# A change to a kernel

A Trainium2 kernel in raw Bass. Each change is traced through the code before it is run; then its result is given, and at the end why.

## The inputs

From the reference program:

~~~python
D_MODEL = 1024
BATCH = 1
SEQ = 256
DEPTH = 2
HEAD_DIM = 64
BRANCH_WIDTH = D_MODEL
N_BRANCH = 3
SSM_INNER = BRANCH_WIDTH
SSM_HEAD_DIM = 64
SSM_HEADS = SSM_INNER // SSM_HEAD_DIM
SSM_GROUPS = 4
SSM_HEADS_PER_GROUP = SSM_HEADS // SSM_GROUPS
SSM_STATE = 128
SSM_CONV_DIM = SSM_INNER + 2 * SSM_GROUPS * SSM_STATE
CONV_WIDTH = 4
SSD_CHUNK = 128
SWA_HEADS = BRANCH_WIDTH // HEAD_DIM
SWA_KV_HEADS = 4
SWA_GROUP = SWA_HEADS // SWA_KV_HEADS
SWA_WINDOW = 128
SWA_BLOCK = 128
FOX_HEADS = BRANCH_WIDTH // HEAD_DIM
FOX_BLOCK = 128
ROPE_THETA = 10000.0
NORM_EPS = 1e-6
IN_SIZES = (SSM_CONV_DIM, SSM_INNER, SSM_HEADS,
            SWA_HEADS * HEAD_DIM, SWA_KV_HEADS * HEAD_DIM, SWA_KV_HEADS * HEAD_DIM, BRANCH_WIDTH,
            FOX_HEADS * HEAD_DIM, FOX_HEADS * HEAD_DIM, FOX_HEADS * HEAD_DIM, FOX_HEADS, BRANCH_WIDTH,
            N_BRANCH * D_MODEL)
N_IN = sum(IN_SIZES)
DEPTH_2 = 1
MEM_LEN = 256
SSM_WIDTH = 512
SSM_GROUP = 16
SSM_STATE_2 = 64
def setup_inputs(seed=0):
    out = dict(first_inputs(seed))
    for name, value in second_inputs(seed + 1).items():
        if name != "x":
            out[name + "_2"] = value
    return out
def setup_inputs(seed=0):
    import zlib
    import numpy as np
    out = dict(_drawn_inputs(seed))
    spreads = {}
    factors = {'sinks': 3.731,
     'g_mem_2': 8.0,
     'lam_re_2': 64.0,
     'log_dt_2': 173.504,
     'c_im_2': 28.816,
     'g_q_2': 26.126,
     'g_k_2': 35.378,
     'g_qm_2': 6.594,
     'g_km_2': 7.961,
     'b_group_2': 52.976,
     'b_expert_2': 36.951,
     'lam_im_2': 8.0,
     'b_re_2': 8.0,
     'b_im_2': 8.0,
     'c_re_2': 8.0,
     'w_glu_2': 4.385,
     'g_ffn_2': 6.909}
    for name, (base, spread) in spreads.items():
        noise = np.random.default_rng([zlib.crc32(name.encode()), seed]).standard_normal(out[name].shape)
        drawn = base * np.exp(spread * noise) if base else spread * noise
        out[name] = __import__('jax').numpy.asarray(drawn.astype(out[name].dtype))
    for name, factor in factors.items():
        out[name] = (out[name] * factor).astype(out[name].dtype)
    return out
~~~

## The kernel

This version passes the check below. Parts that the changes do not touch are left out, as marked.

~~~python
from contextlib import ExitStack
from dataclasses import dataclass
import numpy as np
import concourse.bass as bass
from concourse import mybir
F32 = mybir.dt.float32
F32R = mybir.dt.float32r
BF16 = mybir.dt.bfloat16
I32 = mybir.dt.int32
ALU = mybir.AluOpType
ACT = mybir.ActivationFunctionType
AX = mybir.AxisListType.X
ADD, SUB, MUL, MAX, MIN = ALU.add, ALU.subtract, ALU.mult, ALU.max, ALU.min
P = 128
D = 1024
S = 256
T = S // P
# ... lines 18 to 26 left out
CH = 512
# ... lines 28 to 42 left out
EXP, FF = 32, 512
NGRP, EPG = 4, 8
MORE = 3
BLOCKS = EXP + MORE
PAIRS = (BLOCKS + 1) // 2
UNITS_OF = 12
N_UNITS = UNITS_OF * BLOCKS
# ... lines 50 to 63 left out
    for _ in range(head):
# ... lines 65 to 71 left out
    for _ in main:
        pass
def run(steps):
    for _ in steps:
# ... lines 76 to 79 left out
        for _ in range(pieces):
            next(main)
    for _ in main:
        pass
def idle(n):
    for _ in range(n):
# ... lines 86 to 91 left out
    def __call__(self, sem, by=1):
        self.n[sem.name] = self.n.get(sem.name, 0) + by
        return self.n[sem.name]
class Own:
    def __init__(self, engine, sem):
        self.engine, self.sem, self.n = engine, sem, {}
        self.last = None
    def did(self, inst, sem=None, value=None):
        sem = self.sem if sem is None else sem
        if value is None:
            value = self.n.get(sem.name, 0) + 1
        self.n[sem.name] = value
        inst.then_inc(sem, 1)
        self.last = (sem, value)
    def prev(self):
        sem, value = self.last
        self.engine.wait_ge(sem, value)
class Banks:
    def __init__(self, slots):
        self.slots, self.at = slots, 0
# ... lines 112 to 145 left out
def build(nc, d, out):
    ctx = ExitStack()
    with ctx:
# ... lines 149 to 154 left out
        def sem(name):
            return ctx.enter_context(nc.semaphore(name))
        own_act, own_dve, own_pool = sem("act"), sem("dve"), sem("pool")
        in_ident, in_consts, in_cols, in_rows, in_mem, in_pos = (sem("in_" + n) for n in ("ident", "consts", "cols", "rows", "mem", "pos"))
        in_x = [sem(f"in_x{i}") for i in range(2)]
        in_rows2, in_final, in_glu, in_router, stored = (sem(n) for n in ("in_rows2", "in_final", "in_glu", "in_router", "stored"))
# ... lines 161 to 166 left out
        full = [sem(f"full{i}") for i in range(8)]
        drained = [sem(f"drained{i}") for i in range(8)]
# ... lines 169 to 180 left out
        quarter_scaled, quarter_used, x_final = sem("quarter_scaled"), sem("quarter_used"), sem("x_final")
        in_moe = [sem(f"in_moe{i}") for i in range(6)]
        m_hi, m_lo, m_used = sem("m_hi_made"), sem("m_lo_made"), sem("m_used")
        in_gain, ht_hi_made, ht_lo_made, mask_ready, slots_ready = (sem(n) for n in ("in_gain", "ht_hi_made", "ht_lo_made", "mask_ready", "slots_ready"))
# ... lines 185 to 190 stand in the diff
        h_hi, h_lo = sb("h_hi", KD * S, F32R), sb("h_lo", KD * S, F32R)
        y_hi, y_lo = sb("y_hi", KD * S, F32R), sb("y_lo", KD * S, F32R)
        merged = sb("merged", T * D)
# ... lines 194 to 196 left out
        bias_rows = [sb(f"bias{i}", CH) for i in range(2)]
# ... lines 198 to 200 left out
        scratch = [sb(f"scratch{i}", CH) for i in range(4)]
# ... lines 202 to 205 left out
        selmask = sb("selected_mask", T * S, BF16)
        bank_all = ctx.enter_context(nc.psum_tensor("bank", [P, 8 * CH], F32))
        banks = [bank_all[:, i * CH:(i + 1) * CH] for i in range(8)]
        ident, upto, ones_gt = consts[:, 0:128], consts[:, 128:256], consts[:, 256:512]
# ... lines 210 to 217 left out
        x3, m3 = tok(x_t[:, :]), tok(merged[:, :])
# ... lines 219 to 254 left out
        red_g = stat(T)
        g_gate, g_hot, key_g = stat(T), stat(T * NGRP), stat(T)
        ep = stat(T * EPG)
        by_group = stat(T * EXP)
        top1, top2, hot1, hot2, tot, key_1, key_2 = stat(T), stat(T), stat(T * EPG), stat(T * EPG), stat(T), stat(T), stat(T)
# ... lines 260 to 418 left out
        y_out = [merged[:, i * D:(i + 1) * D] for i in range(2)]
        slots = [over_tile(f"slots{i}", CH, f"scratch{i}")[:, :].rearrange("p (t b s) -> p t b s", t=T, b=2) for i in range(2)]
        router = by_k(R[1][:, 0:KD * (NGRP + EXP)], KD)
        gain_row = R[1][:, D:2 * D]
        place, value = (bias_rows[0][:, 72 * i:72 * i + 72].rearrange("p (t e) -> p t e", t=T) for i in range(2))
        both = bias_rows[0][:, 0:144].rearrange("p (q e) -> p q e", q=2 * T)
        more_hot = bias_rows[0][:, 144:240].rearrange("p (j e) -> p j e", j=MORE)
        chosen, second = (bias_rows[0][:, 240 + 64 * i:304 + 64 * i] for i in range(2))
        count, over, rank = (bias_rows[0][:, 368 + 32 * i:400 + 32 * i] for i in range(3))
        more_e = bias_rows[0][:, 464:467]
        row_f = bias_rows[0][:, 470:472]
        more_i = bias_rows[1][:, 0:MORE].bitcast(I32)
# ... lines 431 to 436 stand in the diff
            return [by_k(a[:, t, :], KD)[:, :, half * 64:(half + 1) * 64] for a in ht], apart(gained[:, t, half * CH:(half + 1) * CH], KD)
        def halves(n):
            hi, lo = w_halves[n % 4]
            _, cols, k = pieces[n]
            return tuple(a[:, 0:k * cols].rearrange("p (k n) -> p k n", k=k) for a in (hi, lo))
        def raw_of(n):
            c = (n % 6) * PK * CH
            _, cols, k = pieces[n]
            return w_raw[:, c:c + k * cols].rearrange("p (k n) -> p k n", k=k)
        acc, used_at, last_pv = {}, {}, {}
# ... lines 447 to 449 left out
        def tensor_program(e):
# ... lines 451 to 454 left out
            def take(ring, key):
                b = ring.turn()
                uses[b] += 1
                if uses[b] > 1:
                    e.wait_ge(drained[b], uses[b] - 1)
                acc[key] = (b, uses[b])
                return b, banks[b]
            def await_drained(key):
                b, n = acc[key]
                e.wait_ge(drained[b], n)
            def transposes(key, blocks, width=4, first=0):
                for g, b0 in enumerate(range(0, len(blocks), width), first):
# ... lines 467 to 469 left out
                    done.then_inc(full[b], 1)
# ... lines 471 to 504 left out
            def dense(chunks):
                for c in chunks:
# ... lines 507 to 510 left out
                    if c.out == "turned":
# ... lines 512 to 515 left out
                        done.then_inc(full[b], 1)
# ... lines 517 to 519 left out
                    if c.whole:
                        mine = []
                        for i in range(T * c.n_k // PK):
# ... lines 523 to 531 left out
                            if k0 + PK == c.n_k:
                                done.then_inc(full[b], 1)
# ... lines 534 to 547 left out
                    for k0 in range(0, c.n_k, c.pk):
# ... lines 549 to 552 left out
                        for t, (b, bank) in enumerate(got):
# ... lines 554 to 557 left out
                            if ends:
                                done.then_inc(full[b], 1)
# ... lines 560 to 564 left out
            def attention(tag, units, heads, dv, keys_of, products, rest, v_of, p_buf, pT_buf):
                per_bank = min(CH // dv, heads)
                filled = {}
                for i in range(len(units) + 2):
                    if i < len(units):
# ... lines 570 to 572 left out
                        last = [products(h0 + j, t, got[j][1][:, 0:keys], not rest) for j in range(2)]
                        for added in rest:
                            last = [added(h0 + j, t, got[j][1][:, 0:keys]) for j in range(2)]
                        for j in range(2):
                            last[j].then_inc(full[got[j][0]], 1)
                    if 1 <= i <= len(units):
# ... lines 579 to 586 left out
                        done.then_inc(full[b], 1)
                    if i >= 2:
# ... lines 589 to 592 left out
                        for j in range(2):
# ... lines 594 to 605 left out
                            if filled[g] == per_bank:
                                done.then_inc(full[b], 1)
                    yield
            def mamba(l):
                for half in range(2):
                    await_drained((((f"xbc{half}", l), 1), 1))
                    transposes(("raw", l, half), blocks_of(xbc[half], KD))
                    if half == 0:
# ... lines 614 to 617 left out
                        done.then_inc(full[b], 1)
# ... lines 619 to 628 left out
                e.matmul(bank[:, 16:32], upto, adt[:, 1, :], start=True, stop=True).then_inc(full[b], 1)
# ... lines 630 to 632 left out
                for g in range(0, GROUPS, 2):
# ... lines 634 to 636 left out
                    done.then_inc(full[b], 1)
                yield
                for t in range(T):
# ... lines 640 to 642 left out
                    done.then_inc(full[b], 1)
                yield
                todo = [(t, g) for t in range(T) for g in range(GROUPS)]
                for n in range(len(todo) + 1):
                    if n < len(todo):
# ... lines 648 to 652 left out
                        done.then_inc(full[b], 1)
                    if n >= 1:
# ... lines 655 to 664 left out
                        done.then_inc(full[b], 1)
# ... lines 666 to 688 left out
            def forget(l):
# ... lines 690 to 697 left out
                done.then_inc(full[b], 1)
# ... lines 699 to 745 left out
            def sparse():
# ... lines 747 to 751 left out
                for t in range(T):
                    for par in range(2):
# ... lines 754 to 757 left out
                        done.then_inc(full[b], 1)
# ... lines 759 to 778 left out
            def ssm():
# ... lines 780 to 782 left out
                def inputs(u):
                    k, j2 = divmod(u, 2)
                    e.wait_ge(in_b[k % 2], 32 * (k // 2 + 1))
                    for w in range(2):
# ... lines 787 to 789 left out
                        done.then_inc(full[b], 1)
                def outputs(k):
# ... lines 792 to 798 left out
                    done.then_inc(full[b], 1)
# ... lines 800 to 812 left out
                for k in range(0, 4, 2):
# ... lines 814 to 817 left out
                    done.then_inc(full[b], 1)
# ... lines 819 to 823 left out
            def route_quarter(q):
# ... lines 825 to 831 left out
                if q == 3:
                    done.then_inc(full[b], 1)
# ... lines 834 to 844 left out
            def moe():
                gate_up, down, turned, chosen_banks, misc = Banks([0, 1]), Banks([2, 3]), Banks([4]), Banks([5, 6]), Banks([7])
# ... lines 847 to 856 left out
                e.matmul(bank[:, 2 * EXP:3 * EXP], ones, m1, start=False, stop=True).then_inc(full[b], 1)
                def select(q, f, ring=chosen_banks):
# ... lines 859 to 864 left out
                    done.then_inc(full[b], 1)
                def rows_of(q):
# ... lines 867 to 871 left out
                    done.then_inc(full[b], 1)
                def turn_hidden(x):
# ... lines 874 to 877 left out
                    done.then_inc(full[b], 1)
# ... lines 879 to 886 left out
                for x in range(BLOCKS + 1):
                    for i in range(units_in(x)):
# ... lines 889 to 899 left out
                        if i == units_in(x) - 4 and x:
                            await_drained(("hid", x - 1))
                            got = [take(down, ("down", x - 1, n)) for n in range(2)]
                        e.wait_ge(m_lo, u + 1)
                        hi, lo = unit_halves(u)
                        if x < BLOCKS and i < 8:
# ... lines 906 to 914 left out
                        done.then_inc(m_used, 1)
# ... lines 916 to 918 left out
                            if f == 0:
                                e.wait_ge(slots_ready, q + 1)
                            select(q, f)
                        if x % 2 and i == 11 and q < PAIRS:
# ... lines 923 to 928 stand in the diff
                e.wait_ge(masks_made, 1)
                weave(dense(L[l]["mamba"]), mamba(l), n_pieces(L[l]["mamba"]), MAMBA)
                weave(dense(L[l]["window"]), window(l), n_pieces(L[l]["window"]), WINDOW)
                weave(dense(L[l]["forget"]), forget(l), n_pieces(L[l]["forget"]), FORGET)
                if l < LAYERS - 1:
                    weave(dense(L[l]["last"]), next_norm(l + 1), n_pieces(L[l]["last"]), NEXT)
                else:
                    weave(dense(L[l]["last"]), prepare(), n_pieces(L[l]["last"]), PREPARE)
# ... lines 937 to 943 left out
            weave(dense(e2["last"]), bridge(), n_pieces(e2["last"]), BRIDGE)
# ... lines 945 to 953 left out
        def vector_program(v):
# ... lines 955 to 957 left out
            def await_full(key):
                b, n = acc[key]
                v.wait_ge(full[b], n)
                return b, n, banks[b]
            def await_drained(key):
                b, n = acc[key]
                v.wait_ge(drained[b], n)
            def tt(out_, a, b, op, sem=None, value=None):
                o.did(v.tensor_tensor(out_, a, b, op), sem, value)
            def ts(out_, a, s1, s2, op0, op1=None, sem=None, value=None):
                o.did(v.tensor_scalar(out_, a, s1, s2, op0) if op1 is None else v.tensor_scalar(out_, a, s1, s2, op0, op1), sem, value)
            def stt(out_, a, s1, b, op0, op1, sem=None, value=None):
                o.did(v.scalar_tensor_tensor(out_, a, s1, b, op0, op1), sem, value)
# ... lines 971 to 994 left out
            def split_half(s, half):
                for j in range(T):
# ... lines 997 to 1000 left out
                    tt(by_k(scratch[2 + j][:, :], 4), by_k(bank[:, :], 4), bc(small_cols[:, s.col0 + 4 * half:s.col0 + 4 * half + 4], P), MUL, drained[b], n)
# ... lines 1002 to 1017 left out
            def do_split(s):
# ... lines 1019 to 1025 left out
                if s.col0 is None:
                    for g, (hi, lo), k in groups:
                        b, n, bank = await_full(("split", s.tag, g))
                        v.wait_ge(half_made, nx(half_made))
                        tt(lo, by_k(bank[:, 0:w * P], w), hi.bitcast(F32), SUB, drained[b], n)
                    return
                for g in range(len(groups) + 1):
                    if g < len(groups):
# ... lines 1034 to 1037 left out
                        tt(by_k(scratch[2 + g % 2][:, 0:w * P], w), by_k(bank[:, 0:w * P], w), bc(small_cols[:, s.col0 + k:s.col0 + k + w], P), MUL, drained[b], n)
# ... lines 1039 to 1042 left out
            def evict(c, tiles):
                for t in tiles if c.out != "turned" else ():
                    if c.out == "silu":
# ... lines 1046 to 1049 left out
                        stt(c.dst(t), e_t[:, 0:c.n], 1.0, bank[:, 0:c.n], ADD, MUL, drained[b], n)
                    elif c.out == "branch" and c.whole:
# ... lines 1052 to 1054 left out
                        if c.first:
                            stt(c.dst(t), g, 1.0, bank[:, :], ADD, MUL, drained[b], n)
                        else:
                            stt(g, g, 1.0, bank[:, :], ADD, MUL, drained[b], n)
                            o.prev()
                            tt(c.dst(t), c.dst(t), g, ADD, merged_ready)
                    elif c.out == "branch":
                        await_drained(((c.name[0], "gate", c.name[2]), t))
                        b, n, bank = await_full((c.name, t))
                        if c.first:
                            stt(c.dst(t), scratch[2 + t][:, :], 1.0, bank[:, :], ADD, MUL, drained[b], n)
                        else:
                            stt(scratch[2 + t][:, :], scratch[2 + t][:, :], 1.0, bank[:, :], ADD, MUL, drained[b], n)
                            o.prev()
                            tt(c.dst(t), c.dst(t), scratch[2 + t][:, :], ADD, merged_ready)
                    elif c.out == "residual":
# ... lines 1071 to 1073 left out
                        else:
                            stt(c.dst(t), bank[:, :], 0.5, c.dst(t), MUL, ADD, drained[b], n)
# ... lines 1076 to 1114 left out
            def mamba(l):
# ... lines 1116 to 1160 left out
                for t in range(T):
                    b, n, bank = await_full(("cb", l, t))
                    tt(cb[:, t, :, :], bank[:, :].rearrange("p (g l) -> p g l", g=GROUPS), causal01.unsqueeze(1).to_broadcast([P, GROUPS, P]), MUL, drained[b], n)
# ... lines 1164 to 1296 left out
            def forget(l):
                v.wait_ge(cum_made, l + 1)
                b, n, bank = await_full(("cum", l))
                for r0 in (32, 96):
                    lo = cum[r0:r0 + 32, :]
                    stt(lo, bank[r0:r0 + 32, 0:S], -1.0, lo.bitcast(F32), MUL, SUB, *((drained[b], n) if r0 == 96 else ()))
# ... lines 1303 to 1400 left out
            def sparse():
# ... lines 1402 to 1438 left out
                for t in range(T):
# ... lines 1440 to 1461 left out
                    for _ in range(TOPK // 8):
                        o.did(v.max(top, isc))
                        o.prev()
                        o.did(v.match_replace(isc, top, isc, STRUCK))
                        o.prev()
                    ts(isc, isc, STRUCK, None, ALU.is_equal)
# ... lines 1468 to 1473 stand in the diff
            def memory():
                ts(g_qm, g_qm, 128 ** -0.5, None, MUL)
                o.prev()
# ... lines 1477 to 1491 left out
                for i, (x_, gain) in enumerate(sides):
                    tt(heads(x_), heads(x_), of(r, i).unsqueeze(3).to_broadcast([P, T, 4, 128]), MUL)
                for i, (x_, gain) in enumerate(sides):
                    o.prev()
                    tt(heads(x_), heads(x_), gain.unsqueeze(1).unsqueeze(1).to_broadcast([P, T, 4, 128]), MUL, heads_ready)
# ... lines 1497 to 1499 left out
            def ssm():
# ... lines 1501 to 1538 left out
                def skip(k):
                    b, n, bank = await_full(("ys", k))
                    dcol = small_cols[:, COLS2["d_skip"] + k:COLS2["d_skip"] + k + 1]
                    stt(ysT[:, k, :], uT[:, k, :], dcol, bank[:, 0:S], MUL, ADD, drained[b], n)
# ... lines 1543 to 1603 left out
            def route():
# ... lines 1605 to 1611 left out
                for t in range(T):
                    stt(lg3[:, t, :], lv[:, t, 0:NGRP], r[:, t:t + 1], b_grp, MUL, ADD)
                    stt(le3[:, t, :], lv[:, t, NGRP:NGRP + EXP], r[:, t:t + 1], b_exp, MUL, ADD, *((drained[b], n) if t == T - 1 else ()))
# ... lines 1615 to 1644 left out
            def route_more():
# ... lines 1646 to 1655 left out
                narrow = scratch[3][:, 0:MORE * EXP].rearrange("p (j e) -> p j e", j=MORE)
                tt(narrow, more_hot, index_row.unsqueeze(1).to_broadcast([P, MORE, EXP]), MUL)
                o.prev()
                o.did(v.tensor_reduce(both[:, :, EXP:BLOCKS], wide, AX, ADD))
# ... lines 1660 to 1662 left out
                for t in range(T):
                    ts(place[:, t, EXP:BLOCKS], place[:, t, EXP:BLOCKS], 128.0, None, SUB)
            def slots_of(q):
                for t in range(T):
                    tt(slots[q % 2][:, t, :, :], unit_row.unsqueeze(1).to_broadcast([P, 2, P]), bc(place[:, t, 2 * q:2 * q + 2], P), ALU.is_equal,
                       slots_ready if t == T - 1 else None)
            def weights():
                tt(tok(lg), tok(lg), bc(g_gate, NGRP), SUB, soft_in)
                tt(top2, top2, top1, SUB, soft_in)
                yield
                v.wait_ge(exp_soft, 2)
                o.did(v.tensor_reduce(red_g, tok(lg), AX, ADD))
                ts(tot, top2, 1.0, None, ADD)
                o.prev()
                tt(tot, tot, red_g, MUL)
                o.prev()
                o.did(v.reciprocal(top1, tot))
                o.prev()
# ... lines 1681 to 1686 stand in the diff
            def rows_to_store(q):
                b, n, bank = await_full(("rows", q))
                ts(row_f, bank[:, 0:4:2], 0.0, SKIP, ALU.is_equal, MUL)
                o.did(v.tensor_copy(row_factors[:, 2 * q:2 * q + 2], bank[:, 1:4:2]), factors_made)
                o.prev()
                stt(row_i[:, 2 * q:2 * q + 2], bank[:, 0:4:2], -1.0, row_f, ADD, ADD, drained[b], n)
# ... lines 1693 to 1697 left out
            def moe():
# ... lines 1699 to 1714 left out
                for x in range(BLOCKS + 1):
                    for i in range(units_in(x)):
# ... lines 1717 to 1720 left out
                        if y is not None and y < BLOCKS:
                            bg, ng = acc[("gate", y)]
                            v.wait_ge(drained[bg], ng)
                            bu, nu = acc[("up", y)]
                            v.wait_ge(m_used, first_unit(y) + 8)
                            v.wait_ge(factors_made, y // 2 + 1)
                            stt(by_k(hid[y % 2], 4), apart(banks[bu][:, :], 4), row_factors[:, y:y + 1], by_k(hid[y % 2], 4), MUL, MUL, drained[bu], nu)
                        if x and i == (3 if x < BLOCKS else 0):
# ... lines 1729 to 1731 left out
                            tt(lo[:, :], bank[:, :], hi[:, :].bitcast(F32), SUB, drained[b], n)
# ... lines 1733 to 1739 left out
                        if x % 2 and i == 9 and q + 1 < PAIRS:
                            slots_of(q + 1)
                        if (x, i) == (1, 5):
# ... lines 1743 to 1758 stand in the diff
                    split_half(L[l]["h"], 0)
                yield
                split_half(L[l]["h"], 1)
                row_factor()
                yield
                if l == 0:
                    v.wait_ge(in_ident, 16)
                    v.wait_ge(in_consts, 16)
# ... lines 1767 to 1772 stand in the diff
                yield
            def next_norm(l):
                yield
                split_half(L[l]["h"], 0)
                yield
            for l in range(LAYERS):
# ... lines 1779 to 1782 left out
                if l < LAYERS - 1:
                    weave(dense(L[l]["last"]), next_norm(l + 1), n_pieces(L[l]["last"]), NEXT)
                else:
                    weave(dense(L[l]["last"]), prepare(), n_pieces(L[l]["last"]), PREPARE)
            r = rms_factor()
            v.wait_ge(in_final, 16)
            for t in range(T):
                stt(x3[:, t, :], x3[:, t, :], r[:, t:t + 1], R[9][:, 0:D], MUL, MUL, scaled_made)
            normalize(x3, normed2)
# ... lines 1792 to 1802 left out
        def scalar_program(a):
# ... lines 1804 to 1807 left out
            def await_full(key):
                b, n = acc[key]
                a.wait_ge(full[b], n)
                return b, banks[b]
            def await_drained(key):
                b, n = acc[key]
                a.wait_ge(drained[b], n)
            def feed(upto):
                while n_fed[0] <= min(upto, n_halved - 1):
# ... lines 1817 to 1821 left out
                    a.copy(halves(n)[0], raw_of(n)).then_inc(w_hi, 1)
# ... lines 1823 to 1837 left out
            def split_half(s, half):
                for j in range(T):
                    await_drained(("split", s.tag, 2 * half + j))
                    a.copy(s.pair[0][:, 4 * half:4 * half + 4, j * P:(j + 1) * P], by_k(scratch[2 + j][:, :], 4)).then_inc(half_made, 1)
            def do_split(s):
                w = width_of(s)
                if s.whole:
                    for g, (dst,), k in groups_of(s) if s.col0 is None else ():
                        b, bank = await_full(("split", s.tag, g))
                        if s.scale is None:
                            a.copy(dst, by_k(bank[:, 0:w * P], w)).then_inc(drained[b], 1)
# ... lines 1849 to 1851 left out
                for g, (hi, lo), k in groups_of(s):
                    if s.col0 is None:
                        b, bank = await_full(("split", s.tag, g))
                        a.copy(hi, by_k(bank[:, 0:w * P], w)).then_inc(half_made, 1)
                    else:
                        await_drained(("split", s.tag, g))
                        a.copy(hi, by_k(scratch[2 + g % 2][:, 0:w * P], w)).then_inc(half_made, 1)
            def evict(c, tiles):
                if c.out == "turned":
# ... lines 1861 to 1863 left out
                    a.copy(c.dst, bank[0:c.n, 0:S]).then_inc(drained[b], 1)
                    return
                for t in tiles:
                    if c.out == "plain":
                        b, bank = await_full((c.name, t))
                        if c.whole:
                            a.copy(c.dst(t), bank[:, 0:c.n]).then_inc(drained[b], 1)
# ... lines 1871 to 1873 left out
                    elif c.out == "silu":
# ... lines 1875 to 1877 left out
                        a.activation(scratch[len(silus) % 2][:, 0:c.n], bank[:, 0:c.n], ACT.Tanh, scale=row_h[:, t:t + 1]).then_inc(tanh_made, 1)
# ... lines 1879 to 1882 left out
                    elif c.out == "gate":
# ... lines 1884 to 1888 left out
                        a.activation(scratch[2 + t][:, :], bank[:, :], ACT.Tanh, scale=row_h[:, t:t + 1]).then_inc(drained[b], 1)
# ... lines 1890 to 1912 left out
            def copy_out(key, dst):
                b, bank = await_full(key)
                a.copy(dst, bank).then_inc(drained[b], 1)
            def copy_blocks(key, yT_, n_k):
                w = min(4, n_k)
                for g in range(T * n_k // w):
                    t, k = divmod(g * w, n_k)
                    b, bank = await_full(key + (g,))
                    a.copy(yT_[:, k:k + w, t * P:(t + 1) * P], by_k(bank[:, 0:w * P], w)).then_inc(drained[b], 1)
# ... lines 1922 to 1924 left out
            def mamba(l):
# ... lines 1926 to 1936 left out
                for g in range(4):
                    t, k = divmod(4 * g, KD)
                    b, bank = await_full(("x_tok", l, g))
                    a.copy(x_tok[:, t, k * P:(k + 4) * P], bank[:, :]).then_inc(drained[b], 1)
# ... lines 1941 to 1945 left out
                a.copy(b_tok, bank[:, :].rearrange("p (g n) -> p g n", g=GROUPS)).then_inc(drained[b], 1)
# ... lines 1947 to 1950 left out
                for g in range(0, GROUPS, 2):
                    b, bank = await_full(("state", l, g))
                    a.copy(state[:, g * 256:(g + 2) * 256], bank[:, :]).then_inc(drained[b], 1)
# ... lines 1954 to 1967 left out
            def attention(tag, units, heads, dv, keys_of, p_buf, pT_buf, stats_of, sink=False):
# ... lines 1969 to 1971 left out
                for i in range(len(units) + 2):
# ... lines 1973 to 1980 left out
                    if 1 <= i <= len(units):
                        n = 2 * keys_of(units[i - 1][0])
                        b, bank = await_full(("pt", tag, i - 1))
                        a.copy(pT_buf[(i - 1) % 2][:, 0:n], bank[:, 0:n]).then_inc(drained[b], 1)
# ... lines 1985 to 1996 left out
            def window(l):
                b, bank = await_full(("inv", l, 0))
                a.copy(inverse, bank[0:3, 0:S]).then_inc(drained[b], 1)
# ... lines 2000 to 2072 left out
            def fill(q, f):
                b, bank = await_full(("xt", q, f))
                a.copy(xt[q % 2][0][:, f:f + 2, :], by_k(bank[:, :], 2)).then_inc(drained[b], 1)
            def high_half(u):
                a.wait_ge(in_moe[(u // 2) % 6], 16 * (u // 12 + 1))
                if u >= RING:
                    a.wait_ge(m_used, u - RING + 1)
# ... lines 2080 to 2085 left out
                a.copy(unit_halves(u)[0], unit_raw(u)).then_inc(m_hi, 1)
            def copy_quarter(q):
                half, t = QUARTERS[q]
                b, bank = await_full(("split", "ffn", q))
                a.copy(h_all[:, 4 * half:4 * half + 4, t * P:(t + 1) * P], by_k(bank[:, :], 4)).then_inc(drained[b], 1)
# ... lines 2091 to 2094 left out
            def high_quarter(q):
                a.wait_ge(gained_made, q + 1)
                dst, src = quarter_of(q)
                a.copy(dst[0], src).then_inc(ht_hi_made, 1)
# ... lines 2099 to 2111 left out
            def moe():
# ... lines 2113 to 2119 left out
                for x in range(BLOCKS + 1):
                    for i in range(units_in(x)):
                        u = first_unit(x) + i
                        if i == 0 and x >= 2:
                            a.wait_ge(m_used, u)
                            if x >= 4:
                                a.wait_ge(scattered[x % 2], 16 * (x // 2 - 1))
                            for n in range(2):
                                b, _ = acc[("down", x - 2, n)]
                                a.copy(y_out[x % 2][:, n * CH:(n + 1) * CH], banks[b][:, :]).then_inc(drained[b], 1)
                        if x and i == (3 if x < BLOCKS else 0):
                            b, bank = await_full(("hid", x - 1))
                            a.copy(hid_t[(x - 1) % 2][0][:, :], bank[:, :]).then_inc(hid_hi_made, 1)
                        if u + LOOK < N_UNITS:
# ... lines 2134 to 2141 left out
                        if x < BLOCKS and i == 5:
                            b, n = acc[("gate", x)]
                            a.wait_ge(m_used, first_unit(x) + 4)
                            a.wait_ge(factors_made, x // 2 + 1)
                            a.activation(by_k(hid[x % 2], 4), apart(banks[b][:, :], 4), ACT.Silu, scale=row_factors[:, x:x + 1]).then_inc(drained[b], 1)
# ... lines 2147 to 2156 stand in the diff
                    a.wait_ge(in_x[0], 16 * T)
                yield
                split_half(L[l]["h"], 1)
                if l == 0:
                    squares(x3, normed, 0)
# ... lines 2162 to 2165 left out
                squares(x3, normed, 1).then_inc(squares_summed, 1)
                a.wait_ge(factor_made, l + 1)
                yield
                if l == 0:
                    a.wait_ge(in_gates, 16 * LAYERS)
                    a.copy(gates_half[0], gates_raw).then_inc(gates_hi, 1)
                yield
            def next_norm(l):
# ... lines 2174 to 2177 left out
                squares(x3, normed, 0)
# ... lines 2179 to 2201 left out
        def pool_program(g):
# ... lines 2203 to 2224 left out
            def scale_quarter(k):
# ... lines 2226 to 2235 left out
                g.tensor_tensor(c0, c0, tmc[1], SUB)
# ... lines 2237 to 2240 left out
            def braided():
                g.wait_ge(bias_used, sum(c.bias is not None for e in L for c in e["forget"] + e["last"]))
                for k in range(4):
                    scale_quarter(k)
            def store_rows(x):
                for key in (("rows", x // 2), ("down", x, 0), ("down", x, 1)):
                    b, n = acc[key]
                    g.wait_ge(drained[b], n)
                g.indirect_dma_start(d["y_rows"][:, :], bass.IndirectOffsetOnAxis(ap=row_i[:, x:x + 1], axis=0), y_out[x % 2][:, :], None,
                                     bounds_check=2 * S - 1, oob_is_err=False).then_inc(scattered[x % 2], 16)
            def moe():
                for q in range(4):
                    if q == 3:
                        norm_root()
# ... lines 2255 to 2263 stand in the diff
            store_gates()
            for l in range(LAYERS):
                per = len([c for c in L[l]["forget"] + L[l]["last"] if c.bias is not None])
                gate_biases(per * l + 2)
# ... lines 2268 to 2271 left out
            for _ in range(3):
# ... lines 2273 to 2276 left out
        def sync_program(s):
# ... lines 2278 to 2293 left out
            def load_rows(l):
# ... lines 2295 to 2298 left out
                s.dma_start(rows[:, 0:80], d["rows"][:, r0:r0 + 80].to_broadcast([P, 80])).then_inc(in_rows, 16)
            def prepare():
# ... lines 2301 to 2306 left out
                s.dma_start(pos_i[:, T:T + S], d["pos"].to_broadcast([P, S])).then_inc(in_pos, 16)
# ... lines 2308 to 2316 left out
            def ssm():
                yield
                for u in range(8):
                    if u in (1, 3):
                        for w in range(2):
                            b, n = acc[("bu", u // 2, 1, w)]
                            s.wait_ge(full[b], n)
                        load_b(u // 2 + 2)
                    if u in (3, 5):
                        b, n = acc[("ys", (u - 3) // 2)]
                        s.wait_ge(full[b], n)
# ... lines 2328 to 2334 left out
            def load_x(half):
                for t in range(T):
                    s.dma_start(x3[:, t, half * CH:(half + 1) * CH], d["x"][t * P:(t + 1) * P, half * CH:(half + 1) * CH]).then_inc(in_x[half], 16)
            load_x(0)
            s.dma_start(ident, d["consts"][:, 0:P]).then_inc(in_ident, 16)
            feed(0)
            s.dma_start(small_cols[:, :], d["cols"]).then_inc(in_cols, 16)
            load_x(1)
            feed(2)
# ... lines 2344 to 2349 stand in the diff
                run(dense(L[l]["first"] + L[l]["mamba"] + L[l]["window"] + L[l]["forget"]))
                if l < LAYERS - 1:
                    run(dense(L[l]["last"]))
                else:
                    weave(dense(L[l]["last"]), prepare(), n_pieces(L[l]["last"]), PREPARE)
            r0 = ROWS2["small"]
            n_small = 64 * 2 + 128 * 2 + NGRP + EXP
            s.dma_start(rows2[:, :], d["rows"][:, r0:r0 + n_small].to_broadcast([P, n_small])).then_inc(in_rows2, 16)
            b, n = acc[("memT", 3)]
            s.wait_ge(full[b], n)
            s.dma_start(R[9][:, 0:D], d["rows"][:, ROWS2["final"]:ROWS2["final"] + D].to_broadcast([P, D])).then_inc(in_final, 16)
# ... lines 2361 to 2381 left out
            def bridge():
# ... lines 2383 to 2387 left out
                s.dma_start(gain_row, d["rows"][:, ROWS2["ffn"]:ROWS2["ffn"] + D].to_broadcast([P, D])).then_inc(in_gain, 16)
                s.wait_ge(y_ssm_done, 1)
                b, n = acc[("split", ("mem", 2), 1)]
                s.wait_ge(full[b], n)
# ... lines 2392 to 2394 left out
            weave(dense(e2["last"]), bridge(), n_pieces(e2["last"]), BRIDGE)
            load_half(0, "w_up", 1)
            for x in range(1, BLOCKS + 1):
                if x == EXP:
                    s.wait_ge(more_ready, 1)
                    more = [s.value_load(more_i[0:1, j:j + 1], min_val=0, max_val=EXP - 1) for j in range(MORE)]
                for y, kind in ((x, "w_gate"), (x, "w_up"), (x - 1, "w_down")):
# ... lines 2402 to 2414 stand in the diff
    c[:, 0:128] = np.eye(P)
    c[:, 128:256] = i[:, None] <= i[None, :]
    c[:, 256:384] = 1.0
    c[:, 384:512] = i[:, None] > i[None, :]
# ... lines 2419 to 2435 left out
def kernel(**inputs):
# ... lines 2437 to 2495 left out
    d["y_rows"] = nc.dram_tensor("y_rows", (2 * S, D), F32, kind="Internal").ap()
# ... lines 2497 to 2500 left out
~~~

## The check

Each version is built for the chip and then run in the instruction-level simulator with its race detector on. The run must end, and the outputs must be finite and agree with the reference within bounds. A version can fail by a data race, a semaphore race, a deadlock, NaN or inf, wrong values, a read of memory that it has not written, or a refusal by the build. The simulator fills memory that was never written with NaN and refuses most reads of bytes that still belong to an earlier tile. The race detector takes semaphore waits and drains, with what follows from them, as order. Queue order serves between TensorE's matmuls and transposes, except in the row-tile case below; on another engine it does not order a compute instruction's write after an earlier compute instruction's read, whatever the distance. It also counts as data races, when nothing orders them, two engines on one PSUM bank and 32-partition quadrant, reads included; two matmuls from different row tiles of one tiling mode into one bank and quadrant; and two Pool instructions in which different Q7 cores both read or both write the same 16 partitions, the cores being counted from each operand's start partition. A wait on an engine's compute instruction covers its earlier compute instructions. Most reads of SBUF or PSUM bytes last written under another tensor's name are refused, padding included.

## Change 1, to the kernel above

~~~diff
--- before.py
+++ after.py
@@ -185,6 +185,7 @@
         router_ready, gained_made, pairs_ready, factors_made = (sem(n) for n in ("router_ready", "gained_made", "pairs_ready", "factors_made"))
         more_ready, hid_hi_made = (sem(n) for n in ("more_ready", "hid_hi_made"))
         scattered, in_y = ([sem(f"{n}{i}") for i in range(2)] for n in ("scattered", "in_y"))
+        zeros_made, rows_zeroed, last_weighted = sem("zeros_made"), sem("rows_zeroed"), sem("last_weighted")
         consts = sb("consts", 1280)
         small_cols = sb("small_cols", d["cols"].shape[1])
         x_t = sb("x", T * D)
@@ -431,6 +432,9 @@
         row_i = bias_rows[1][:, 4:4 + 2 * PAIRS].bitcast(I32)
         row_factors = bias_rows[1][:, 40:40 + 2 * PAIRS]
         value_factor = bias_rows[1][:, 80:80 + T * 4 * PAIRS].rearrange("p (t e i) -> p t e i", t=T, i=2)
+        last_slots = scratch[2][:, 0:T * P]
+        last_turned = bias_rows[1][:, CH - T * P:CH]
+        last_w, last_1, last_2 = g_gate, red_g, tot
         unit_row, token_row, index_row = consts[:, 1088:1216], consts[:, 1216:1218], consts[:, 1218:1250]
         def quarter_of(q):
             half, t = QUARTERS[q]
@@ -923,6 +927,18 @@
                             if q == 1:
                                 e.wait_ge(pairs_ready, 2)
                             rows_of(q)
+                        if (x, i) == (BLOCKS - 1, 6):
+                            e.wait_ge(last_weighted, 1)
+                            b, bank = take(misc, ("last",))
+                            for t in range(T):
+                                done = e.transpose(bank[:, t * P:(t + 1) * P], last_slots[:, t * P:(t + 1) * P], ident)
+                            done.then_inc(full[b], 1)
+                await_drained(("last",))
+                for n in range(2):
+                    await_drained(("down", BLOCKS - 1, n))
+                    for t in range(T):
+                        b, bank = take((gate_up, chosen_banks)[n], ("final", n, t))
+                        e.matmul(bank[:, :], last_turned[:, t * P:(t + 1) * P], y_out[(BLOCKS - 1) % 2][:, n * CH:(n + 1) * CH], start=True, stop=True).then_inc(full[b], 1)
             for l in range(LAYERS):
                 weave(dense(L[l]["first"]), first(l), n_pieces(L[l]["first"]), FIRST, 0)
                 e.wait_ge(in_consts, 16)
@@ -1468,6 +1484,7 @@
                     o.prev()
                     tt(isc, isc, valid, MUL)
                     o.prev()
+                    v.wait_ge(rows_zeroed, 16)
                     ts(selmask[:, t * S:(t + 1) * S], isc, -1.0, -NEG, ADD, MUL, sel_ready)
                     yield
                 yield from attention("dsa", UNITS_DSA, 8, HD, lambda t: S, y_dsa, att["dsa"])
@@ -1681,6 +1698,20 @@
                 tt(top2, top2, top1, MUL)
                 o.prev()
                 yield
+            def last_block_slots():
+                tt(last_w, value[:, :, BLOCKS - 1], token_row, SUB)
+                o.prev()
+                tt(last_1, last_w, top1, MUL)
+                tt(last_2, last_w, top2, MUL)
+                o.prev()
+                tt(last_1, top1, last_1, SUB)
+                o.prev()
+                tt(last_w, last_1, last_2, ADD)
+                o.prev()
+                j = (BLOCKS - 1) % 2
+                for t in range(T):
+                    tt(last_slots[:, t * P:(t + 1) * P], slots[(BLOCKS - 1) // 2 % 2][:, t, j, :].bitcast(F32), last_w[:, t:t + 1].to_broadcast([P, P]), MUL,
+                       last_weighted if t == T - 1 else None)
             def pairs(e0, e1):
                 o.did(v.tensor_copy(value_factor[:, :, e0:e1, 0], value[:, :, e0:e1]))
                 o.did(v.tensor_copy(value_factor[:, :, e0:e1, 1], bc(nrm[2], e1 - e0)), pairs_ready)
@@ -1743,16 +1774,22 @@
                             next(weighing)
                         if x % 2 == 0 and x and i == 1 and x // 2 < PAIRS:
                             rows_to_store(x // 2)
-                b, n = acc[("down", BLOCKS - 1, 1)]
-                v.wait_ge(m_used, N_UNITS)
-                v.wait_ge(scattered[(BLOCKS - 1) % 2], 16 * ((BLOCKS - 1) // 2))
-                o.did(v.tensor_copy(y_out[(BLOCKS - 1) % 2][:, CH:D], banks[b][:, :]), drained[b], n)
+                        if (x, i) == (BLOCKS - 2, 5):
+                            last_block_slots()
+                        if (x, i) == (BLOCKS - 1, 10):
+                            b, n, bank = await_full(("last",))
+                            o.did(v.tensor_copy(last_turned, bank[:, 0:T * P]), drained[b], n)
                 for t in range(T):
                     v.wait_ge(in_y[t], 16)
                     yt = R[2 + t][:, :].rearrange("p (c d) -> p c d", c=2)
                     stt(x3[:, t, :], yt[:, 0, :], top1[:, t:t + 1], x3[:, t, :], MUL, ADD)
                     o.prev()
-                    stt(x3[:, t, :], yt[:, 1, :], top2[:, t:t + 1], x3[:, t, :], MUL, ADD, x_final)
+                    stt(x3[:, t, :], yt[:, 1, :], top2[:, t:t + 1], x3[:, t, :], MUL, ADD)
+                o.prev()
+                for n in range(2):
+                    for t in range(T):
+                        _, _, bank = await_full(("final", n, t))
+                        tt(x3[:, t, n * CH:(n + 1) * CH], x3[:, t, n * CH:(n + 1) * CH], bank[:, :], ADD, x_final)
             def first(l):
                 if l == 0:
                     v.wait_ge(in_cols, 16)
@@ -1767,6 +1804,7 @@
                     o.did(v.tensor_copy(maskbf[:, 0:3 * P], consts[:, 512:896]))
                     o.did(v.tensor_copy(picks[:, :], consts[:, 1250:1267]))
                     o.did(v.memset(lf2, 0.0))
+                    o.did(v.memset(selmask[:, :], 0.0), zeros_made)
                     o.did(v.tensor_copy(idbf[:, :], ident), masks_made)
                     v.wait_ge(gates_hi, 1)
                     tt(gates_half[1], gates_raw, gates_half[0].bitcast(F32), SUB, gates_lo)
@@ -2147,10 +2185,11 @@
                         if (x, i) == (1, 3):
                             softmax(lg)
                             softmax(top2)
-                b, n = acc[("down", BLOCKS - 1, 0)]
                 a.wait_ge(m_used, N_UNITS)
                 a.wait_ge(scattered[(BLOCKS - 1) % 2], 16 * ((BLOCKS - 1) // 2))
-                a.copy(y_out[(BLOCKS - 1) % 2][:, 0:CH], banks[b][:, :]).then_inc(drained[b], 1)
+                for n in range(2):
+                    b, _ = acc[("down", BLOCKS - 1, n)]
+                    a.copy(y_out[(BLOCKS - 1) % 2][:, n * CH:(n + 1) * CH], banks[b][:, :]).then_inc(drained[b], 1)
             def first(l):
                 if l == 0:
                     split_half(L[l]["h"], 0)
@@ -2255,9 +2294,9 @@
                     dst, src = quarter_of(q)
                     g.wait_ge(ht_hi_made, q + 1)
                     g.tensor_tensor(dst[1], src, dst[0].bitcast(F32), SUB).then_inc(ht_lo_made, 1)
+                g.wait_ge(rows_zeroed, 16)
                 for x in range(BLOCKS - 1):
                     store_rows(x)
-                store_rows(BLOCKS - 1)
             o.did(g.memset(minus_half, -0.5))
             o.prev()
             norm_root()
@@ -2344,6 +2383,10 @@
             s.dma_start(consts[:, P:1280], d["consts"][:, P:1280]).then_inc(in_consts, 16)
             for l in range(LAYERS):
                 load_rows(l)
+                if l:
+                    s.wait_ge(zeros_made, 1)
+                    s.dma_start(d["y_rows"].rearrange("(p c) (g n) -> p (c g) n", p=P, n=T * S // 2),
+                                selmask[:, :].bitcast(F32).unsqueeze(1).to_broadcast([P, 2 * S * D // P // (T * S // 2), T * S // 2])).then_inc(rows_zeroed, 16)
                 if l == 0:
                     for m in range(LAYERS):
                         s.dma_start(gates_raw[:, m * G:(m + 1) * G], d["rows"][:, ROWS1[m] + 80:ROWS1[m] + 80 + 3 * D].rearrange("a (p g) -> p (a g)", p=P)).then_inc(in_gates, 16)
@@ -2402,13 +2445,14 @@
                     for j in range(2 if y < BLOCKS else 0):
                         load_half(y, kind, j)
             for i in range(2):
-                s.wait_ge(scattered[i], 16 * ((BLOCKS + 1 - i) // 2))
+                s.wait_ge(scattered[i], 16 * ((BLOCKS - i) // 2))
             for t in range(T):
                 s.dma_start(R[2 + t][:, :], d["y_rows"][2 * t * P:2 * (t + 1) * P, :].rearrange("(p c) d -> p (c d)", c=2)).then_inc(in_y[t], 16)
-            for t in range(T):
-                s.wait_ge(x_final, t + 1)
-                s.dma_start(out[t * P:(t + 1) * P, :], x3[:, t, :]).then_inc(stored, 16)
-            s.wait_ge(stored, 16 * T)
+            for n in range(2):
+                for t in range(T):
+                    s.wait_ge(x_final, n * T + t + 1)
+                    s.dma_start(out[t * P:(t + 1) * P, n * CH:(n + 1) * CH], x3[:, t, n * CH:(n + 1) * CH]).then_inc(stored, 16)
+            s.wait_ge(stored, 32 * T)
 def shape_constants():
     i = np.arange(P)
     c = np.zeros((P, 1280), np.float32)
~~~

### Trace

**Step 1. The hunks in order.**
- Semaphores `zeros_made`, `rows_zeroed`, `last_weighted` are added.
- Views are added: `last_slots` (scratch2, columns 0:256), `last_turned` (bias1, columns 256:512), and `last_w`, `last_1`, `last_2` on `g_gate`, `red_g`, `tot`.
- TensorE gains two transposes into the misc bank at unit (34, 6), and four matmuls after the loop in gate_up and chosen banks.
- `sparse` waits on `rows_zeroed` before writing `selmask`.
- `last_block_slots` is defined.
- The VectorE tail loses its copy of half 1 of block 34. It gains the call at (33, 5), the copy of `last_turned` at (34, 10), and four adds from PSUM.
- `first(0)` memsets `selmask`.
- The ScalarE tail copies both halves of block 34.
- Pool waits on `rows_zeroed` and no longer stores block 34.
- Sync zeroes `y_rows` at l = 1, changes its scatter counts, and stores the output in half rows.

**Step 2. Zero fill of `y_rows`.** Block 34 no longer scatters, so its rows would otherwise stay unwritten. The tensor is 512 x 1024. With p=128, c=4, n=256 and g=4 the destination is [128, 16, 256]. The source is `selmask`, 512 bf16 per partition, seen as 256 fp32, broadcast by 2·256·1024/128/256 = 16. The shapes agree. The destination names each element once, and only the source repeats. Runs are 1 KiB, giving about 128 data descriptors on each of 16 engines, far below the HWDGE limit that the Trainium skill gives in "DMA: Bandwidth & Descriptors". `zeros_made` orders the memset before the read. With two layers, `if l:` runs once, so 16 is the full count.

**Step 3. Who may overwrite `selmask` meanwhile?** `sparse` has `v.wait_ge(rows_zeroed, 16)` before the write of each t. Another tile over `selected_mask` would sit in the left-out lines; none is printed. Pool issues its scatters after its own wait on `rows_zeroed`, so each zero lands before the row that replaces it. The final read is reached through the scatter semaphores and inherits that order.

**Step 4. Scatter counts.** Blocks 0..33 give 17 stores per parity. Sync waits 16·((35−0)//2) = 272 and 16·((35−1)//2) = 272. Both match. ScalarE waits for `scattered[0]` ≥ 16·17, which is block 32, the last reader of `y_out[0]`. Block 33 is copied at x = 35, i = 0 into `y_out[1]`.

**Step 5. Weight of the last block.** `value` − 1 is the destination row, since `row_i` is value − 1 plus a skip, and rows are read as 2·token + c. If `token_row` is 2·token + 1, then `last_w` starts as c. For c = 0 the chain gives top1 − 0 + 0 = top1. For c = 1 it gives top1 − top1 + top2 = top2. An unchosen token gets a finite number times a zero slot. The filling of constant columns 1216:1218 is left out, but only that convention fits a value of zero meaning "skip". The `weights` generator finishes top1 and top2 near block 1.

**Step 6. Ordering inside `last_block_slots`.** `last_w` is written, then `o.prev()`. The two products follow, then `o.prev()`, which covers both. `last_1` is rewritten, waited on, then `last_w` is rewritten after its readers were covered. A further `o.prev()` precedes the slot products. No read or write pair is left to VectorE queue order.

**Step 7. Is pair 17 in `slots[1]` at (33, 5)?** A pair is prepared before its first block, so `slots_of(17)` runs at (31, 9), and at x = 33 the test `q + 1 < PAIRS` is 18 < 18, false. The definition of q is left out, but `rows_of` at (33, 11) fits it. Block 34 is member j = 0 of pair 17, as indexed. Later VectorE waits cover the write made at (31, 9).

**Step 8. Space under the new views.** In bias1, `value_factor` ends at 80 + 2·4·18 = 224, below 256. No printed moe line names scratch2 columns 0:256 for another use. The slots lie on scratch0 and scratch1, and `narrow` on scratch3. The placement of `hid` and `hid_t` is left out. Both new views are written under their own tensors' names before being read.

**Step 9. Bank 7 and deadlock.** TensorE takes misc at (34, 6). The previous use is `rows_of(17)`, drained by `rows_to_store(17)` at (34, 1). VectorE made `last_weighted` at (33, 5). VectorE waits for the transposes only at (34, 10), when weight halves have been made ahead. No cycle appears. All transpose operands are fp32, and the output is 256 fp32 in one bank.

**Step 10. Final matmuls.** `last_turned[:, t]` is [slot, token] and `y_out[0]` half n is [slot, 512], so the product is [token, 512], one bank. `await_drained(("last",))` covers the VectorE copy, and `await_drained(("down", 34, n))` covers each ScalarE copy. Four takes use banks 0, 1 and then 5, 6, each waiting for the prior drain. Each group has start and stop, so no accumulated bits matter. Idle slots hold finite values, because x and factor are zero there.

**Step 11. Half 1 moved from VectorE to ScalarE.** The drained increment stays one per use. `m_used` at 420 precedes both copies, so TensorE has left banks 2 and 3. The removed VectorE waits guarded only the removed copy.

**Step 12. Does the earlier load into `R[2]`, `R[3]` lose a guard?** Before, the wait reached block 34's scatter, which implied `m_used` ≥ 420. Now it reaches block 33, copied after `a.wait_ge(m_used, u)` with u = 416. Units 416..419 may still run while the load lands. Were `R[2]` or `R[3]` to hold weight halves, raw slots 4 or 5 (loads 208, 209), or the turned hidden block, this would race. Selection inputs or `xt` would be finished by then. The layout is left out, so this stays open and supports no finding.

**Step 13. Tail.** `x_final` rises in the order (n, t), and sync waits n·2 + t + 1, giving 1..4. An `o.prev()` separates the second `stt` results from the adds. Four stores of 16 reach 64 = `32 * T`.

**Step 14. Weighing.** The printed counts, shapes, banks and waits all close. The riskiest new access is the earlier `in_y` load of step 12, whose deciding layout is unseen. Next is the PSUM read of the final sums, closed by `await_full(("final", n, t))`. The forecast is a pass, with a data race as the main alternative.

Verdict before the run: it passes the check (chance of passing: 72 in 100).

### Result

The version deadlocked.

~~~text
DeadlockException: Deadlock detected!
simulate(): machine quiescent with 9 timeline(s) still parked — deadlock:
  Core 0: DVE is stuck at I-15209 (TensorTensor, kernel.py:982): full0 (Sem136) is 56 and must be >= 91. Everything found on this core that adds to it has run; PE I-10768 (Matmult, kernel.py:941) is the last in program order.
  Core 0: SP is stuck at I-20494 (DMACopy, kernel.py:2454): x_final (Sem209) is 0 and must be >= 1. DVE I-15209 (TensorTensor, kernel.py:982) would add 1, but DVE is stuck at it; 3 more instructions would add to it.
  Core 0: ACT is stuck at I-20508 (EventSemaphore, just after kernel.py:2192): barrier_Pool_Activation_PE_DVE_SP_release (Sem97) is 0 and must be >= 1. PL I-20517 (EventSemaphore) would add 4, but comes 1 instruction after I-20516, where PL is stuck.
  Core 0: PL is stuck at I-20516 (EventSemaphore, just after kernel.py:2288): barrier_Pool_Activation_PE_DVE_SP_gather (Sem96) is 2 and must be >= 4. SP I-20513 (Drain, just after kernel.py:2454) would add 1, but comes 5 instructions after I-20494, where SP is stuck; 1 more instruction would add to it.
  Core 0: PE is stuck at I-20510 (EventSemaphore, just after kernel.py:941): barrier_Pool_Activation_PE_DVE_SP_release (Sem97) is 0 and must be >= 1. PL I-20517 
~~~

## Trying a fix

DVE waits for `full0` ≥ 91 and finds 56, although PE's last contributor, the final matmul, has run. This is `await_full(("final", 0, 0))`. `take` raises `uses[0]` on every second turn of `gate_up`, once for each gate, but the gates of 35 blocks are awaited through `m_used`, and likely no left-out line raises `full[0]` for them: 91 − 35 = 56. Bank 1 carries the same gap for `("final", 0, 1)`. SP's `x_final` 0 and the barrier waits follow; PE's entry is cut. The change's `take((gate_up, chosen_banks)[n], ...)` set it off. The repair needs two banks whose uses all raise `full`. `turned` (4) and `misc` (7) are awaited by count up to `("hid", 34)` and `("last",)`. They differ from banks 5 and 6, which matters because the final adds raise `x_final`, not `drained`.

~~~diff
--- before.py
+++ after.py
@@ -938,5 +938,5 @@
                     await_drained(("down", BLOCKS - 1, n))
                     for t in range(T):
-                        b, bank = take((gate_up, chosen_banks)[n], ("final", n, t))
+                        b, bank = take(chosen_banks if n else (turned, misc)[t], ("final", n, t))
                         e.matmul(bank[:, :], last_turned[:, t * P:(t + 1) * P], y_out[(BLOCKS - 1) % 2][:, n * CH:(n + 1) * CH], start=True, stop=True).then_inc(full[b], 1)
             for l in range(LAYERS):
~~~

Each final product gets its own bank among 4, 7, 5 and 6, and every use of these banks raises `full`, so the four waits can be met. Banks 4 and 7 are drained by VectorE's hidden-block subtraction and its copy to `last_turned`, so neither take should park. What remains is a fault the deadlock hid: wrong weights for the last block. A pass is more likely than not. Chance of passing: 77 in 100.

The patched version passed the check.

The run confirms that the four final sums can be awaited on banks 4, 7, 5 and 6; the patched version was not run on a chip. The patch cures the fault and gives up no part of the change. "The repair needs two banks" is too narrow: a semaphore of its own on the final matmuls would also do. The try guessed that no left-out line raises `full[0]` for the gates; 91 − 56 = `BLOCKS` fits. Banks 0 and 1 still lag.

## Why change 1 failed

A wait for `full[b]` at the number that `take` stored can be met only if `full[b]` has been raised once for each take of that bank up to that one. The rule comes from the code of `take` and `await_full`. Before the change the gate and up takes were safe, because their readers waited on `m_used` and the printed lines take banks 0 and 1 for nothing after them. On a chip the wait could not be met either: the Trainium skill's "Debugging Trainium Hangs" lists unsatisfiable semaphore waits as a cause.

The trace in hindsight. Step 10 stops short of the fault. It says "Four takes use banks 0, 1 and then 5, 6, each waiting for the prior drain." That sentence is true, but it checks only the `drained` side and never asks whether `full` had kept pace with the takes. Step 9 ("No cycle appears") looked at bank 7, and this hang needs no cycle. Step 14 is false where it says "The printed counts, shapes, banks and waits all close", and it closed the final read by quoting `await_full(("final", n, t))`, the very wait that cannot be met.

The printed code gave the sign. The readers of `("gate", y)` and `("up", y)` use `acc` only for the bank or its drain count and wait on `m_used`, and the products' own increment is `done.then_inc(m_used, 1)`. Some matmul lines are left out, so this made the missing increments likely rather than certain.

The race left open in step 12 was not confirmed. The patched version has the same early load and passed; the layout remains unprinted.

To carry over. When a change takes a PSUM bank for a new purpose and waits on it by a take count, check that every earlier take of that bank raised the same semaphore, and not only that each was drained.
